# A change to a kernel

A Trainium2 kernel in Tile. Each change is traced through the code before it is run; then its result is given, and at the end why.

## The inputs

From the reference program:

~~~python
D_MODEL = 1024
BATCH = 1
SEQ = 256
DEPTH = 2
N_MIXERS = 2
N_HEADS = 16
HEAD_DIM = D_MODEL // N_HEADS
MOBA_BLOCK = 256
MOBA_TOPK = 3
Q_CHUNK = 32
ROPE_THETA = 10000.0
CONV_WIDTH = 3
D_FF = 2816
RMS_EPS = 1e-6
NEG_INF = -1e30
N_CONV_LAYERS = (DEPTH + 1) // 2
N_ATTN_LAYERS = DEPTH // 2
DEPTH_2 = 1
HEAD_DIM_2 = 64
Q_BLOCK = 128
EPS = 1e-6
NEG = -1e30
FORCE_SCORE = 1e4
SB_HEADS = 8
SB_W = SB_HEADS * HEAD_DIM_2
NSA_HEADS = 8
NSA_GROUPS = 2
NSA_HPG = NSA_HEADS // NSA_GROUPS
NSA_W = NSA_HEADS * HEAD_DIM_2
NSA_KV_W = NSA_GROUPS * HEAD_DIM_2
CMP_LEN = 32
CMP_STRIDE = 16
SEL_BLOCK = 64
SEL_TOPN = 4
WINDOW = 256
HGRN_HEADS = 4
HGRN_DK = 128
HGRN_DV = 128
HGRN_K_W = HGRN_HEADS * HGRN_DK
HGRN_V_W = HGRN_HEADS * HGRN_DV
HGRN_CHUNK = 64
N_BRANCH = 3
IN_SPLITS = (SB_W, SB_W, SB_W, NSA_W, 6 * NSA_KV_W, 3 * NSA_HEADS, HGRN_K_W, HGRN_K_W, HGRN_V_W, HGRN_V_W, N_BRANCH * D_MODEL)
IN_WIDTH = sum(IN_SPLITS)
PEER_HEADS = 8
PEER_NKEYS = 128
PEER_TOPK = 16
def setup_inputs(seed=0):
    out = dict(first_inputs(seed))
    for name, value in second_inputs(seed + 1).items():
        if name != "x":
            out[name + "_2"] = value
    return out
def setup_inputs(seed=0):
    import zlib
    import numpy as np
    out = dict(_drawn_inputs(seed))
    spreads = {}
    factors = {'ffn_norm': 3.174,
     'norm_mix_2': 6.92,
     'norm_ffn_2': 64.0,
     'nsa_cmp_pe_2': 31.928,
     'hgrn_norm_2': 24.224,
     'norm_final_2': 8.1}
    for name, (base, spread) in spreads.items():
        noise = np.random.default_rng([zlib.crc32(name.encode()), seed]).standard_normal(out[name].shape)
        drawn = base * np.exp(spread * noise) if base else spread * noise
        out[name] = jnp.asarray(drawn.astype(out[name].dtype))
    for name, factor in factors.items():
        out[name] = (out[name] * factor).astype(out[name].dtype)
    return out
~~~

## The kernel

This version passes the check below. Parts that the changes do not touch are left out, as marked.

~~~python
from collections import deque
from contextlib import ExitStack
import numpy as np
import concourse.bass as bass
import concourse.tile as tile
from concourse import mybir
from concourse._compat import with_exitstack
F32 = mybir.dt.float32
F32R = mybir.dt.float32r
BF16 = mybir.dt.bfloat16
F16 = mybir.dt.float16
I32 = mybir.dt.int32
# ... lines 13 to 17 left out
P = 128
# ... lines 19 to 30 left out
def _weights(inp):
# ... lines 32 to 53 left out
    half = np.arange(32)
    qk = [np.concatenate([64 * (4 * a + h) + 32 * x + half for h in range(4)]) for a in range(4) for x in range(2)]
# ... lines 56 to 107 left out
def _constants():
# ... lines 109 to 127 left out
    msk = []
    for m in (64, 32, 16, 8, 4, 2, 1):
# ... lines 130 to 133 left out
        msk.append((r // (2 * m) == c // (2 * m)) & (r % (2 * m) < m) & (c % (2 * m) >= m))
    msk.append(r == c)
    put("hg_lev", np.concatenate(lev, axis=1))
    put("hg_msk", np.concatenate(msk, axis=1))
# ... lines 138 to 143 left out
    for tt in range(2):
# ... lines 145 to 215 left out
class K:
# ... lines 217 to 268 left out
    def mm3(self, out, wh, wl, xh, xl, start, stop):
        mm = self.nc.tensor.matmul
        mm(out, wh, xh, start=start, stop=False, skip_group_check=True)
        mm(out, wh, xl, start=False, stop=False, skip_group_check=True)
        mm(out, wl, xh, start=False, stop=stop, skip_group_check=True)
# ... lines 274 to 321 left out
    def tok_rows(self, acc, ws, banks, xh, xl, w):
        mm = self.nc.tensor.matmul
        for k, (hi, lo) in ws:
            for tt, ch in banks:
                ts, c = slice(tt * P, (tt + 1) * P), slice(ch * 512, ch * 512 + w)
                o = acc[tt][ch][:, :w]
                mm(o, xh(k)[:, ts], hi[:, c], start=k == 0, stop=False, skip_group_check=True)
                mm(o, xl(k)[:, ts], hi[:, c], start=False, stop=False, skip_group_check=True)
                mm(o, xh(k)[:, ts], lo[:, c], start=False, stop=k == NK - 1, skip_group_check=True)
# ... lines 331 to 355 left out
    def rstd(self, sq=None, pool=None, width=D, cols=T, tag="rstd"):
        nc = self.nc
        mm = nc.tensor.matmul
# ... lines 359 to 363 left out
        for t in range(n):
            for m, s in enumerate(sq):
                mm(b[:, t:t + 1], s[:, t * P:(t + 1) * P], self.ones[:, 0:1], start=t == 0 and m == 0, stop=m == len(sq) - 1, skip_group_check=True)
# ... lines 367 to 385 left out
    def spread(self, out, r):
        nc = self.nc
        n = r.shape[1]
        for h in range(0, n, 4):
            b = self.bank()
            c = min(4, n - h)
            for t in range(h, h + c):
                d = self.small.tile([P, P], F32, name="rs_d")
                nc.vector.tensor_scalar(d, self.ident, r[:, t:t + 1], None, ALU.mult)
                nc.tensor.matmul(b[:, (t - h) * P:(t - h + 1) * P], self.ones, d, start=t == h, stop=True, skip_group_check=True)
# ... lines 396 to 524 left out
    def moba(self, need):
# ... lines 526 to 528 left out
        with ExitStack() as c:
# ... lines 530 to 566 left out
            def scores(u):
                bs = [self.bank() for _ in range(2)]
                for o, qs, ke in ((slice(0, 128), slice(0, 128), 128), (slice(128, 384), slice(128, 256), 256)):
                    for i in range(2):
                        rs = slice(64 * i, 64 * i + 64)
                        nc.tensor.matmul(bs[i][:, o], q[rs, u, qs], k[rs, u, 0:ke], start=qs.start == 0, stop=True,
                                         skip_group_check=True, tile_position=(64 * i, 0))
# ... lines 574 to 579 left out
            def pv(u):
                b = self.bank()
                for h0 in (4 * u, 4 * u + 2):
                    o = 256 * (h0 // 2 % 2)
                    for kt in range(2):
                        for i in range(2):
                            h = h0 + i
                            oo = b[64 * i:64 * i + 64, o + 128 * kt:o + 256]
                            nc.tensor.matmul(oo, v[:, kt, 64 * h:64 * h + 64], pt[:, h, 0:256] if kt == 0 else pt[:, h, 256:384],
                                             start=kt == 0 and h % 4 < 2, stop=kt == 1, skip_group_check=True, tile_position=(0, 64 * i))
# ... lines 590 to 646 left out
    def hybrid(self, acc):
        nc, tc = self.nc, self.tc
        xh, xl = (lambda k: self.xh[:, k]), (lambda k: self.xl[:, k])
        with ExitStack() as c:
# ... lines 651 to 661 left out
            def stats():
                self.need(("x", NK - 1, self.serial))
                b = self.bank()
                for i, ss in enumerate((self.ss, ss2)):
                    for t in range(2):
                        nc.tensor.matmul(b[:, 2 * i + t:2 * i + t + 1], ss[:, t * P:(t + 1) * P], self.ones[:, 0:1],
                                         start=i + t == 0, stop=True, skip_group_check=True)
# ... lines 669 to 725 left out
            for k in range(NK):
# ... lines 727 to 730 left out
                for tt in range(2):
                    ts = slice(tt * P, (tt + 1) * P)
                    o, cs = ta[tt][:, :280], slice(512, 792)
                    nc.tensor.matmul(o, xh(k)[:, ts], hi[:, cs], start=k == 0, stop=False, skip_group_check=True)
                    nc.tensor.matmul(o, xl(k)[:, ts], hi[:, cs], start=False, stop=False, skip_group_check=True)
                    nc.tensor.matmul(o, xh(k)[:, ts], lo[:, cs], start=False, stop=k == NK - 1, skip_group_check=True)
# ... lines 737 to 797 left out
    def stick_breaking(self, q, k, v, ov, done):
        nc, tc = self.nc, self.tc
        with ExitStack() as c:
# ... lines 801 to 806 left out
            mm = nc.tensor.matmul
            def part0(u):
                zs = [self.bank() for _ in range(2)]
                for o, ks, qs in ((slice(0, 256), slice(0, 128), slice(0, 256)), (slice(256, 384), slice(128, 256), slice(128, 256))):
                    for i in range(2):
                        rs = slice(64 * i, 64 * i + 64)
                        mm(zs[i][:, o], k[rs, u, ks], q[rs, u, qs], start=o.start == 0, stop=False, skip_group_check=True,
# ... lines 814 to 827 left out
            def part2(z, hi, lo):
                for n, s in enumerate((hi, lo)):
                    mm(z[:, 0:384], tri, s, start=False, stop=n == 1, skip_group_check=True)
                    mm(z[:, 128:256], one, s[:, 2], start=False, stop=n == 1, skip_group_check=True)
# ... lines 832 to 835 left out
            def part3(u, aa):
                if u % 2 == 0:
                    self.sb_o = self.bank()
                for kt in range(2):
                    for i in range(2):
                        h = 2 * u + i
                        o = self.sb_o[64 * i:64 * i + 64, u % 2 * T + 128 * kt:(u % 2 + 1) * T]
                        mm(o, v[:, kt, 64 * h:64 * h + 64], aa[i][:, 0:256] if kt == 0 else aa[i][:, 256:384],
                           start=kt == 0 and u % 2 == 0, stop=kt == 1, skip_group_check=True, tile_position=(0, 64 * i))
# ... lines 845 to 862 left out
    def nsa(self, c, q, k, xc, v, gate, ov):
        nc, tc = self.nc, self.tc
        mm = nc.tensor.matmul
        if True:
# ... lines 867 to 886 left out
            for i in range(2):
# ... lines 888 to 892 left out
                for l in range(16):
                    for g in range(2):
                        gs = slice(64 * g, 64 * g + 64)
                        mm(b[gs, 0:15], wc[:, l], xpe[i][:, g, l], start=l == 0, stop=l == 15, skip_group_check=True, tile_position=(0, 64 * g))
# ... lines 897 to 912 left out
            for tt in range(2):
                for i in range(4):
                    mm(b5[:, tt, i], q[:, i, tt * P:(tt + 1) * P], kc, start=tt + i == 0, stop=True, skip_group_check=True)
# ... lines 916 to 940 left out
            def scores(i, br):
                bs = [self.bank() for _ in range(2)]
                for o, qs, ke in ((slice(0, 128), slice(0, 128), 128), (slice(128, 384), slice(128, 256), 256)):
                    for g in range(2):
                        gs = slice(64 * g, 64 * g + 64)
                        mm(bs[g][:, o], q[gs, i, qs], k[gs, br, 0:ke], start=qs.start == 0, stop=True, skip_group_check=True,
# ... lines 947 to 957 left out
            def pv(i, br, pts):
# ... lines 959 to 961 left out
                for kt in range(2):
                    for g in range(2):
                        vs = slice(128 * br + 64 * g, 128 * br + 64 * g + 64)
                        mm(oo[g][:, 128 * kt:], v[:, kt, vs], pts[g][:, 0:256] if kt == 0 else pts[g][:, 256:384],
                           start=kt == 0 and br == 0 and i % 2 == 0, stop=False, skip_group_check=True, tile_position=(0, 64 * g))
                if br == 1:
                    cs = slice(32 * i, 32 * i + 32)
                    for g in range(2):
                        mm(oo[g], vc[cs, 64 * g:64 * g + 64], pcT[cs, g], start=False, stop=True, skip_group_check=True,
                           tile_position=(32 * i, 64 * g))
                    if i % 2 == 1:
                        nc.vector.tensor_copy(ov[:, i - 1:i + 1], self.ns_o.rearrange("p (a t) -> p a t", a=2))
            s1, s2, al = {}, {}, {h: load_bias(h) for h in (0, 4)}
            for n in range(len(units) + 2):
                if n >= 2:
                    pv(*units[n - 2], s2.pop(n - 2))
                if 0 <= n - 1 < len(units):
                    s2[n - 1] = []
                    for pr in s1.pop(n - 1):
                        s2[n - 1].append(transposes(pr))
                        yield 0.3
                if n < len(units):
                    i, br = units[n]
                    s1[n] = []
                    for g, b in enumerate(scores(i, br)):
                        s1[n].append(soften(4 * g + i, br, b))
                        if br == 1 and i < 3:
                            al[4 * g + i + 1] = load_bias(4 * g + i + 1)
                        yield 0.4
    def hgrn_gates(self, p, hf, hq, hk):
        nc = self.nc
        lb = p.tile([P, 4], F32, name="lb")
        olb = p.tile([P, 4], F32, name="olb")
        nc.vector.tensor_tensor(lb, self.vec("hlb"), self.vec("hlb"), ALU.subtract)
        nc.scalar.activation(lb, lb, AF.Exp)
        nc.vector.reciprocal(olb, lb)
        nc.vector.tensor_tensor(lb, lb, olb, ALU.mult)
        nc.vector.tensor_tensor(lb, lb, lb, ALU.subtract)
        nc.vector.tensor_scalar(olb, lb, -1.0, 1.0, ALU.mult, ALU.add)
        sg = self.sqp.tile([P, 4, T], F32, name="hsg", tag="sq")
        nc.scalar.activation(sg, hq, AF.Sigmoid)
        nc.scalar.activation(hf, hf, AF.Sigmoid)
        nc.vector.tensor_tensor(hq, hq, sg, ALU.mult)
        for h in range(4):
            nc.vector.tensor_scalar(hf[:, h], hf[:, h], olb[:, h:h + 1], lb[:, h:h + 1], ALU.mult, ALU.add)
        nc.vector.tensor_scalar(hk, hf, -1.0, 1.0, ALU.mult, ALU.add)
        nc.vector.tensor_scalar(hf, hf, TINY, None, ALU.max)
        nc.scalar.activation(hf, hf, AF.Ln)
    def hgrn(self, c, q, k, lf, iv, gg, ov):
        nc, tc = self.nc, self.tc
        mm = nc.tensor.matmul
        if True:
            p = c.enter_context(tc.tile_pool(name="hg", bufs=1, reuse_waits="tile"))
            lev = self.con_load(p, "hg_lev", F32R)
            msk = self.con_load(p, "hg_msk").bitcast(I32)
            lfh = p.tile([P, 2, 4, P], F32R, name="lfh")
            lfl = p.tile([P, 2, 4, P], F32R, name="lfl")
            for tt in range(2):
                b = self.bank()
                for h in range(4):
                    nc.tensor.transpose(b[:, h * P:(h + 1) * P], lf[:, h, tt * P:(tt + 1) * P], self.ident)
                self.split(lfh[:, tt], lfl[:, tt], b.rearrange("p (h k) -> p h k", h=4))
            yield 1.2
            osq = self.sqp.tile([P, 4 * T], F32, name="osq", tag="sq")
            x = p.tile([P, 8, 2, P], F32, name="hx")
            at = p.tile([P, 3, P], F32, name="hat")
            def front(h):
                for tt in range(2):
                    for l4 in range(2):
                        b = self.bank()
                        for n, lf in enumerate((lfh, lfl)):
                            if l4 == 0:
                                mm(b[:, 0:128], lf[:, tt, h], lev[:, tt * P:(tt + 1) * P], start=n == 0, stop=n == 1, skip_group_check=True)
                                mm(b[:, 128:512], lf[:, tt, h], lev[:, 256:640], start=False, stop=n == 1, skip_group_check=True)
                            else:
                                mm(b, lf[:, tt, h], lev[:, 640:1152], start=n == 0, stop=n == 1, skip_group_check=True)
                        nc.scalar.activation(x[:, 4 * l4:4 * l4 + 4, tt], b.rearrange("p (l t) -> p l t", l=4), AF.Exp)
                yield 0.5
                for tt in range(2):
                    nc.vector.tensor_tensor(x[:, 0, tt], x[:, 0, tt], (k, q)[tt][:, h, tt * P:(tt + 1) * P], ALU.mult)
                for l in range(1, 8):
                    m = 128 >> l
                    xa = x[:, l].rearrange("p t (b a m) -> p (t b) a m", a=2, m=m)
                    for half, src in ((0, k), (1, q)):
                        s = src[:, h].rearrange("p (b a m) -> p b a m", a=2, m=m)
                        nc.vector.tensor_tensor(xa[:, :, half], xa[:, :, half], s[:, :, half], ALU.mult)
                yield 2.0
            def back(h):
                nc.gpsimd.memset(at, 0.0)
                for ls in (range(1, 5), range(5, 8)):
                    b = self.bank().rearrange("p (l a t) -> p l a t", a=2, t=64)
# ... lines 1053 to 1065 stand in the diff
                    mm(b[:, ts], k[:, h, ts], q[:, h, ts], start=tt == 0, stop=True, skip_group_check=True)
                mm(b[:, 256:384], x[:, 0, 0], x[:, 0, 1], start=False, stop=True, skip_group_check=True)
                nc.vector.copy_predicated(at[:, 0:3:2], msk[:, 7 * P:8 * P][:, None, :].to_broadcast([P, 2, P]),
                                          b[:, :256].rearrange("p (a t) -> p a t", a=2))
                nc.vector.tensor_copy(at[:, 1], b[:, 256:384])
                yield 1.5
                b = self.bank()[:, :T]
                mm(b, iv[:, 0, h * P:(h + 1) * P], at[:, 0:2], start=True, stop=False, skip_group_check=True)
                mm(b[:, 128:], iv[:, 1, h * P:(h + 1) * P], at[:, 2], start=False, stop=True, skip_group_check=True)
                nc.scalar.activation(osq[:, h * T:(h + 1) * T], b, AF.Square)
                nc.vector.tensor_copy(ov[:, h], b)
                yield 0.4
            for h in range(4):
                yield from front(h)
                yield from back(h)
            self.dump("o_hg", ov)
            r, _, spread = self.rstd([osq], p, P, 4 * T, "hr")
            yield 0.3
            yield 0.0
            spread()
            nc.vector.tensor_tensor(gg, gg, r.rearrange("p (h t) -> p h t", h=4), ALU.mult)
            nc.vector.tensor_tensor(ov, ov, gg, ALU.mult)
            yield 3.0
    def peer(self, acc):
        nc, tc = self.nc, self.tc
        mm = nc.tensor.matmul
        HALF = P // 2
        with ExitStack() as c:
            pk = c.enter_context(tc.tile_pool(name="pk", bufs=1, reuse_waits="tile"))
            ri = pk.tile([P, T], BF16, name="ri")
            rj = pk.tile([P, T], BF16, name="rj")
            rg = pk.tile([P, T // 8, 2, 8], F16, name="rg")
            iota = pk.tile([P, P, 2], BF16, name="iota")
            o = CON["iota_j"][0]
            nc.gpsimd.dma_start(iota, self.a["con"][:, o:o + 2 * P].rearrange("p (j t) -> p j t", t=2))
            H = [None, None]
            hp0 = c.enter_context(tc.tile_pool(name="h0", bufs=1, reuse_waits="tile"))
            H[0] = hp0.tile([P, HALF, T], F32, name="H0")
            def u_phase(half, credit):
                for i in range(HALF):
                    if i % 2 == 0:
                        b = self.bank()
                    hi, lo = self.W.get("u")
                    o = b[:, (i % 2) * T:(i % 2 + 1) * T]
                    for k in range(NK):
                        if half == 0 and i == 0:
                            self.need(("h", k))
                        cs = slice(k * P, (k + 1) * P)
                        self.mm3(o, hi[:, cs], lo[:, cs], self.xh[:, k], self.xl[:, k], k == 0 and i % 2 == 0, k == NK - 1)
                    if i % 2 == 1:
                        nc.scalar.activation(H[half][:, i - 1:i + 1], b.rearrange("p (a t) -> p a t", a=2), AF.Gelu)
                    self.pump(credit)
            with ExitStack() as c2:
                rp = c2.enter_context(tc.tile_pool(name="rp", bufs=1, reuse_waits="tile"))
                self.small = self.sqp = rp
                self.W.more = (c2.enter_context(tc.tile_pool(name="hl2", bufs=2, reuse_waits="tile")), self.W.names.index("u") + HALF)
                self.W.ahead = 4
                rp.tile([P, 8], F32, name="gap")
                qh = rp.tile([P, NK, T], F32R, name="qh", tag="qh")
                ql = rp.tile([P, NK, T], F32R, name="ql", tag="ql")
                qT = rp.tile([P, NK, T], F32, name="qT")
                sk = rp.tile([P, P], F32, name="sk")
                nc.gpsimd.dma_start(sk, self.a["sk"])
                g = self.vec("ffn2")
                need = self.residual(acc, g, xh=qh, xl=ql)
                st = {}
                def stats():
                    st["r"], _, st["spread"] = self.rstd()
                    self.dump("x2a", self.x)
                def spread():
                    st["spread"]()
                    for m in range(NK):
                        def one(m=m):
                            t = self.sq[:, m]
                            nc.vector.scalar_tensor_tensor(t, self.x[:, m], g[:, m:m + 1], st["r"], ALU.mult, ALU.mult)
                            self.split(self.xh[:, m], self.xl[:, m], t)
                        self.later(one, 0.75, ("h", m))
                acc = self.lin("peer_q", 8, NK, lambda k: qh[:, k], lambda k: ql[:, k], need=need, hooks={4: stats, 6: spread})
                for i in range(4):
                    self.later(lambda i=i, b=acc[i]: nc.vector.tensor_tensor(
# ... lines 1146 to 1153 left out
            with ExitStack() as c3:
# ... lines 1155 to 1163 left out
                def v_rows(ks, tt):
                    for ch in ((0, 1),) if len(ks) == 1 else ((0,), (1,)):
                        for i, w, s in ks:
                            for x, u in ((self.vh, 0), (self.vl, 0), (self.vh, 1)):
                                for n in ch:
                                    nc.tensor.matmul(acc[tt][n], x[:, s, tt * P:(tt + 1) * P], w[u][:, n * 512:(n + 1) * 512],
                                                     start=i == 0 and x is self.vh and u == 0, stop=i == P - 1 and u == 1, skip_group_check=True)
# ... lines 1171 to 1198 left out
        for tt in range(2):
# ... lines 1200 to 1227 left out
    def routing(self, rp, qT, sk, ri, rj, rg):
        nc, tc = self.nc, self.tc
        mm = nc.tensor.matmul
        with ExitStack() as c:
# ... lines 1232 to 1240 left out
            for tt in range(2):
# ... lines 1242 to 1244 left out
                for h4 in range(2):
                    bs = [self.bank() for _ in range(2)]
                    for h in range(4):
                        for a in range(2):
                            mm(bs[a][:, h * P:(h + 1) * P], qT[64 * a:64 * a + 64, 4 * h4 + h, tt * P:(tt + 1) * P], sk[64 * a:64 * a + 64],
                               start=h == 0, stop=True, skip_group_check=True, tile_position=(64 * a, 0))
# ... lines 1251 to 1342 left out
    def gates(self, pool, H, half, ri, rj, rg, iota):
# ... lines 1344 to 1346 left out
        for t8 in range(T // 8 + 1):
            if t8 < T // 8:
# ... lines 1349 to 1354 left out
                nc.vector.tensor_tensor(oi, iota[:, None, half * HALF:(half + 1) * HALF].to_broadcast([P, 4, HALF, 2]),
# ... lines 1356 to 1359 left out
            if t8 < T // 8:
                bs = [self.bank().rearrange("p (t n i) -> p t n i", t=4, n=2) for _ in range(2)]
                for t in range(8):
                    nc.tensor.matmul(bs[t // 4][:, t % 4], oj[:, t // 2, :, t % 2], gi[:, :, t // 2, :, t % 2],
                                     start=t % 4 == 0, stop=True, skip_group_check=True)
# ... lines 1365 to 1391 left out
~~~

## The check

Each version is built for the chip and then run in the instruction-level simulator with its race detector on. The run must end, and the outputs must be finite and agree with the reference within bounds. A version can fail by a data race, a semaphore race, a deadlock, NaN or inf, wrong values, a read of memory that it has not written, or a refusal by the build. The simulator fills memory that was never written with NaN and refuses most reads of bytes that still belong to an earlier tile. Tile gives a tile its slot at its first write; tiles of one tag take their slots in the order in which the code first writes them, while other ready work may be reordered; a deadlock over slots is found when the kernel is built. The race detector takes semaphore waits and drains, with what follows from them, as order. Queue order serves between TensorE's matmuls and transposes, except in the row-tile case below; on another engine it does not order a compute instruction's write after an earlier compute instruction's read, whatever the distance. It also counts as data races, when nothing orders them, two engines on one PSUM bank and 32-partition quadrant, reads included; two matmuls from different row tiles of one tiling mode into one bank and quadrant; and two Pool instructions in which different Q7 cores both read or both write the same 16 partitions, the cores being counted from each operand's start partition. A wait on an engine's compute instruction covers its earlier compute instructions. Most reads of SBUF or PSUM bytes last written under another tensor's name are refused, padding included.

## Change 1, to the kernel above

~~~diff
--- before.py
+++ after.py
@@ -1053,13 +1053,15 @@
                     for i, l in enumerate(ls):
                         for tt in range(2):
                             mv = x[:, l, tt].rearrange("p (b a m) -> p b a m", a=2, m=P >> l)[:, :, 1]
-                            mm(b[:, i, tt], x[:, l, tt], mv, start=i == tt == 0, stop=True, skip_group_check=True)
+                            n = P - (P >> l) if l < 4 else P
+                            mm(b[:n, i, tt], x[:, l, tt, :n], mv, start=i == tt == 0, stop=True, skip_group_check=True)
                     for i, l in enumerate(ls):
                         m = P >> l
+                        n = P - m if l < 4 else P
                         half = lambda t: t.rearrange("p (b a m) -> p b a m", a=2, m=m)[:, :, 1]
                         for tt in range(2):
-                            nc.vector.copy_predicated(half(at[:, 2 * tt]), half(msk[:, (l - 1) * P:l * P]),
-                                                      b[:, i, tt].rearrange("p (b m) -> p b m", m=m))
+                            nc.vector.copy_predicated(half(at[:n, 2 * tt]), half(msk[:n, (l - 1) * P:l * P]),
+                                                      b[:n, i, tt].rearrange("p (b m) -> p b m", m=m))
                 b = self.bank()
                 for tt in range(2):
                     ts = slice(tt * P, (tt + 1) * P)
~~~

### Trace

1. Hunk, matmul half of `back(h)`: for each `l` in `ls`, `n` is set to `P - (P >> l) if l < 4 else P`. The stationary operand becomes `x[:, l, tt, :n]` and the output becomes `b[:n, i, tt]` in one PSUM bank. The `start=i == tt == 0` flag is unchanged.
   Hunk, copy half: the same `n` cuts `at[:n, 2 * tt]`, `msk[:n, ...]` and `b[:n, i, tt]` in `copy_predicated`. No tag, tile or semaphore is added.

2. Sizes by hand. l=1: m=64, n=64. l=2: m=32, n=96. l=3: m=16, n=112. l=4: n=128. The second group `range(5, 8)` has n=128 for all three. Output columns are 64 per (i, tt), at fp32 offset 128·i + 64·tt. Four levels fill 512 columns, which is one 2 KiB bank.

3. Question: does the cut drop rows that the mask wants? The mask requires `(r % (2 * m) < m)`, so its largest row is 128 - m - 1: 63, 95 and 111 for l=1, 2, 3. Every row at or above n has a false mask. Level l sits at mask slot `(l - 1) * P`, and the list starts at 64, so the slots match. `nc.gpsimd.memset(at, 0.0)` covers the rows that are no longer visited. Dropping those rows loses nothing.

4. Question: are the operands legal? Every slice starts at partition 0. The stationary operand is [128, n] and the moving operand [128, 64], so the output is [n, 64], which equals `b[:n, i, tt]`. In the copy, `half(at[:n, ...])`, `half(msk[:n, ...])` and the rearranged `b[:n, ...]` all have n partitions and (64/m)·m free elements. There is one PSUM input. The contraction still spans all 128 rows at the array's row 0, so no two row tiles meet in the bank. The shapes agree.

5. Question: does the single `start` still cover the bank? In the first group it is true only for i=0, tt=0, meaning l=1, with output `b[:64, 0, 0]`. The Trainium skill's PSUM page states that a `first_mm` matmul clears the bits of the whole 2 KiB bank, but only on the 32-partition quadrants it writes. At n=64 those are quadrants 0 and 1, partitions 0-63. Before the change the output was 128 partitions, and all four quadrants were cleared.

6. Following the rest of the group:
   - l=1, tt=1: columns 64-127, partitions 0-63, bits clear, overwrite. Correct.
   - l=2, tt=0: columns 128-191, partitions 0-95, `start=False`. Quadrants 0 and 1 overwrite; quadrant 2 keeps the bits of whichever matmul used the bank before.
   - l=3: columns 256-383, partitions 0-111. Quadrants 2 and 3 keep old bits.
   - l=4: columns 384-511, all 128 partitions. Quadrants 2 and 3 keep old bits.
   No other matmul of this group has `start` set.

7. Question: are those old bits set? Banks come from `self.bank()`, whose body is left out. Its users are the matmuls elsewhere. In `front(h)`, `mm(b[:, 0:128], ...)` with `mm(b[:, 128:512], ...)`, and the `l4 == 1` matmul, set bits on 512 columns and 128 partitions of four banks per head. The `range(5, 8)` group sets columns 0-383 on all partitions. VectorE and ScalarE accesses do not clear bits. A bank reused after any of these has set bits in quadrants 2 and 3, so the PE adds onto stale values such as log-forget sums. Over four heads and two tt halves, a bank free of such residue every time is not plausible.

8. Does the stale sum reach the output? The l=2 mask admits rows 64-95, the l=3 mask rows 64-79 and 96-111, and the l=4 mask rows 64-71, 80-87, 96-103 and 112-119. `copy_predicated` moves these into `at[:, 0]` and `at[:, 2]`, which feed `mm(b, iv[:, 0, ...], at[:, 0:2], ...)`, then `osq` and `ov`. Nothing in between replaces them.

9. Kind of failure. The residue from earlier matmuls is ordinarily finite, and the accumulation is a PE write, so the copy reads bytes written under the current tile's name. A refusal of the accumulate as a read of an earlier tile's bytes is possible. The second group starts at l=5 with n=128 and clears all quadrants. Ordering is Tile's work on the new slices; no race appears.

10. Weighing: the narrowed first matmul leaves quadrants 2 and 3 uncleared, and levels 2 to 4 add onto old contents that the mask lets through. The forecast is finite wrong values, with a refused stale read as the second possibility.

Verdict before the run: it gives wrong values (chance of passing: 5 in 100).

### Result

The version read memory that it had not written, or went out of bounds.

~~~text
RuntimeError: Attempt to read data for psum tensor bank_9150 (id: 171) accessed memory that's potentially conflicting with
  - bank_9044 (line 243, id: 167)
~~~

## Trying a fix

Step 6 found the fault, and step 9 the refusal: `bank_9150` (id 171) is likely the first group's bank, whose uncleared quadrants still hold `bank_9044` (id 167). The opening matmul must write four quadrants; starting with l=4, where n is 128, keeps every narrowed shape.

~~~diff
--- before.py
+++ after.py
@@ -1051,9 +1051,9 @@
                 for ls in (range(1, 5), range(5, 8)):
                     b = self.bank().rearrange("p (l a t) -> p l a t", a=2, t=64)
-                    for i, l in enumerate(ls):
+                    for i, l in reversed(list(enumerate(ls))):
                         for tt in range(2):
                             mv = x[:, l, tt].rearrange("p (b a m) -> p b a m", a=2, m=P >> l)[:, :, 1]
                             n = P - (P >> l) if l < 4 else P
-                            mm(b[:n, i, tt], x[:, l, tt, :n], mv, start=i == tt == 0, stop=True, skip_group_check=True)
+                            mm(b[:n, i, tt], x[:, l, tt, :n], mv, start=l == ls[-1] and tt == 0, stop=True, skip_group_check=True)
                     for i, l in enumerate(ls):
                         m = P >> l
~~~

The groups now open at l=4 and l=7, both with 128 output partitions, so all four quadrants are cleared before any narrower matmul. Later outputs use disjoint columns, find clear bits and overwrite. The copies read only rows written in this tile, and the mask drops nothing. Tile and bank counts stay the same. A remaining risk is a second refusal over the partial last quadrant at n=112, but its unwritten rows are never read. A pass is likely. Chance of passing: 92 in 100.

The patched version passed the check.

The run confirms that opening each group with a full-height matmul removes the refusal and gives values within bounds; the patched version was not run on a chip. The patch cures the fault and gives up no narrowed shape. The message names no matmul and the body of `bank()` is left out, but only the first group's matmuls were narrowed; the second group's all still wrote 128 partitions, as before the change. "must write four quadrants" is too strong: `start` on every matmul here would also do, as none accumulates.

## Why change 1 failed

By the Trainium skill's PSUM page, a `first_mm` matmul clears the written-bits only on the quadrants that it writes. Before the change, the l=1 output had 128 partitions, so its `start` covered every later level. After it, levels 2 to 4 accumulate in the uncleared quadrants wherever an old bit is set, and that accumulate reads the earlier tile's bytes, which the check refuses.

On a chip the results would be at risk too: the same page states that a matmul without `first_mm` accumulates where the bit is set, with wrong numbers and no error (not run).

The trace in hindsight. Steps 5 to 8 reached the cause. Step 9 chose the wrong class: "The residue from earlier matmuls is ordinarily finite, and the accumulation is a PE write, so the copy reads bytes written under the current tile's name." It rested on the copy's read; its next sentence did call a refusal of the accumulate possible, but step 10 ranked that second. Step 7 had already said that "the PE adds onto stale values", and adding onto a value reads it.

The check's text points to this in advance, once the accumulate is counted as a read: "Most reads of SBUF or PSUM bytes last written under another tensor's name are refused". `b = self.bank()` is called anew for each group, so a set bit that the group's own matmuls did not leave comes from before the group: from an earlier use of the bank, or from the state in which the kernel found it. The refusal stops the run before any output can be compared, so the refused read comes ahead of wrong values. Step 10 had the two in the reverse order.

Step 9 also limited NaN to a never-used bank, which does not bear on the result. The sizes, masks and columns in steps 2 to 4 recount correctly. Step 8 is inexact in one place: `at[:, 2]` feeds the next matmul, `mm(b[:, 128:], iv[:, 1, h * P:(h + 1) * P], at[:, 2], ...)`, and not the one it quotes; its point stands.

To carry over. When a change narrows the output partitions of the matmul that carries `start`, check that every 32-partition quadrant that later `start=False` matmuls write in that bank is still covered by an earlier `start` for the same tile, or was set to zero first. In this check, an accumulate onto a previous tile's bytes is refused as a read before any wrong value is compared.
